# Differential attention: the sixteen meta-token keys' three high/low products stacked along the contraction of one matmul

A Trainium2 kernel in raw Bass, reviewed for correctness before it was run.

## The reference

~~~python
import math
import jax, jax.numpy as jnp
from jax import lax
import numpy as np
D_MODEL = 1024
BATCH = 1
SEQ = 512
DEPTH = 4
CHUNK = 64
N_META = 16
N_MIXERS = 3
N_POOL_LAYERS = (DEPTH + 2) // 3
N_DIFF_LAYERS = (DEPTH + 1) // 3
N_CONV_LAYERS = DEPTH // 3
POOL_WINDOWS = (2, 4, 8, 16)
POOL_GROUP = D_MODEL // len(POOL_WINDOWS)
DA_HEADS = 8
DA_HEAD_DIM = D_MODEL // (2 * DA_HEADS)
Q_BLOCK = 128
REL_BUCKETS = 32
REL_MAX_DIST = 128
CONV_WIDTH = 31
FFN_HIDDEN = ((8 * D_MODEL + 3 * 256 - 1) // (3 * 256)) * 256
RMS_EPS = 1e-6
LN_EPS = 1e-5
SUBLN_EPS = 1e-5
kernel_name = 'hybrid_pool_diffattn_conformer_trunk'
def rmsnorm(x, g, eps=RMS_EPS):
    xf = x.astype(jnp.float32)
    y = xf * lax.rsqrt(jnp.mean(xf * xf, axis=-1, keepdims=True) + eps)
    return (y * g.astype(jnp.float32)).astype(x.dtype)
def layernorm(x, g, b, eps=LN_EPS):
    xf = x.astype(jnp.float32)
    mu = jnp.mean(xf, axis=-1, keepdims=True)
    var = jnp.mean(jnp.square(xf - mu), axis=-1, keepdims=True)
    y = (xf - mu) * lax.rsqrt(var + eps)
    return (y * g.astype(jnp.float32) + b.astype(jnp.float32)).astype(x.dtype)
def chunk_id(pos):
    return jnp.where(pos < N_META, 0, 1 + (pos - N_META) // CHUNK)
def t5_bucket(rel):
    half = REL_BUCKETS // 2
    max_exact = half // 2
    offset = jnp.where(rel > 0, half, 0)
    n = jnp.abs(rel)
    log_ratio = jnp.log(jnp.maximum(n, 1).astype(jnp.float32) / max_exact) / math.log(REL_MAX_DIST / max_exact)
    large = jnp.minimum(max_exact + (log_ratio * (half - max_exact)).astype(jnp.int32), half - 1)
    return offset + jnp.where(n < max_exact, n, large)
def trailing_mean(xg, win):
    L = xg.shape[1]
    cs0 = jnp.pad(jnp.cumsum(xg.astype(jnp.float32), axis=1), ((0, 0), (1, 0), (0, 0)))
    lagged = jnp.pad(cs0, ((0, 0), (win, 0), (0, 0)))[:, 1:L + 1]
    count = jnp.minimum(jnp.arange(1, L + 1), win).astype(jnp.float32)[None, :, None]
    return (cs0[:, 1:] - lagged) / count
def pool_mixer(h, w, b, scale):
    B_, L, _ = h.shape
    groups = []
    for g, win in enumerate(POOL_WINDOWS):
        hg = h[..., g * POOL_GROUP:(g + 1) * POOL_GROUP]
        groups.append(trailing_mean(hg, win).astype(h.dtype) - hg)
    pooled = jnp.stack(groups, axis=2)
    mixed = jnp.einsum('blgc,gcd->blgd', pooled, w).reshape(B_, L, D_MODEL)
    return (mixed + b) * scale
def diff_attention(h, w_qkv, w_o, lq1, lk1, lq2, lk2, subln_g, rel_bias_table, lam_init):
    B_, L, _ = h.shape
    q, k, v = jnp.split(h @ w_qkv, 3, axis=-1)
    Lp = -(-L // Q_BLOCK) * Q_BLOCK
    pad = ((0, 0), (0, Lp - L), (0, 0))
    q = jnp.pad(q, pad).reshape(B_, Lp, DA_HEADS, 2, DA_HEAD_DIM)
    k = jnp.pad(k, pad).reshape(B_, Lp, DA_HEADS, 2, DA_HEAD_DIM)
    v = jnp.pad(v, pad).reshape(B_, Lp, DA_HEADS, 2 * DA_HEAD_DIM)
    f32 = jnp.float32
    lam = (jnp.exp(jnp.sum(lq1.astype(f32) * lk1.astype(f32)))
           - jnp.exp(jnp.sum(lq2.astype(f32) * lk2.astype(f32))) + lam_init)
    key_pos = jnp.arange(Lp, dtype=jnp.int32)
    key_chunk = chunk_id(key_pos)
    n_blk = Lp // Q_BLOCK
    qb = q.reshape(B_, n_blk, Q_BLOCK, DA_HEADS, 2, DA_HEAD_DIM).transpose(1, 0, 2, 3, 4, 5)
    scale = DA_HEAD_DIM ** -0.5
    def one_block(args):
        qi, blk = args
        q_pos = blk * Q_BLOCK + jnp.arange(Q_BLOCK, dtype=jnp.int32)
        s = jnp.einsum('bqhcd,bkhcd->bhcqk', qi, k).astype(f32) * scale
        bias = rel_bias_table.astype(f32)[t5_bucket(key_pos[None, :] - q_pos[:, None])]
        s = s + bias.transpose(2, 0, 1)[None, :, None]
        mask = key_chunk[None, :] <= chunk_id(q_pos)[:, None]
        p = jax.nn.softmax(jnp.where(mask, s, -jnp.inf), axis=-1)
        wts = p[:, :, 0] - lam * p[:, :, 1]
        return jnp.einsum('bhqk,bkhe->bqhe', wts.astype(v.dtype), v)
    o = lax.map(one_block, (qb, jnp.arange(n_blk, dtype=jnp.int32)))
    o = o.transpose(1, 0, 2, 3, 4).reshape(B_, Lp, DA_HEADS, 2 * DA_HEAD_DIM)[:, :L]
    o = rmsnorm(o, subln_g, SUBLN_EPS) * (1.0 - lam_init)
    return o.reshape(B_, L, D_MODEL) @ w_o
def conformer_conv(h, w_in, b_in, dw_w, dw_b, ln_g, ln_b, w_out, b_out):
    a, gate = jnp.split(h @ w_in + b_in, 2, axis=-1)
    u = a * jax.nn.sigmoid(gate)
    u = jnp.pad(u, ((0, 0), (CONV_WIDTH - 1, 0), (0, 0)))
    u = lax.conv_general_dilated(u, dw_w[:, None, :], window_strides=(1,), padding='VALID',
                                 dimension_numbers=('NWC', 'WIO', 'NWC'),
                                 feature_group_count=D_MODEL) + dw_b
    u = jax.nn.silu(layernorm(u, ln_g, ln_b))
    return u @ w_out + b_out
def swiglu_ffn(h, w_gate, w_up, w_down):
    return (jax.nn.silu(h @ w_gate) * (h @ w_up)) @ w_down
def _normal(k, shape, scale):
    return jax.random.normal(k, shape, jnp.float32) * scale
def setup_inputs(seed: int = 0) -> dict:
    key = jax.random.key(seed)
    ks = jax.random.split(key, 32)
    D, F = D_MODEL, FFN_HIDDEN
    return {
        'x': _normal(ks[0], (BATCH, SEQ, D), 1.0),
        'meta_tokens': _normal(ks[1], (N_META, D), 1.0),
        'norm_mix_g': 1.0 + _normal(ks[2], (DEPTH, D), 0.05),
        'norm_ffn_g': 1.0 + _normal(ks[3], (DEPTH, D), 0.05),
        'final_norm_g': 1.0 + _normal(ks[4], (D,), 0.05),
        'rel_bias_table': _normal(ks[5], (REL_BUCKETS, DA_HEADS), 0.5),
        'pool_w': _normal(ks[6], (N_POOL_LAYERS, len(POOL_WINDOWS), POOL_GROUP, POOL_GROUP), POOL_GROUP ** -0.5),
        'pool_b': _normal(ks[7], (N_POOL_LAYERS, D), 0.02),
        'pool_scale': 0.5 + _normal(ks[8], (N_POOL_LAYERS, D), 0.05),
        'attn_w_qkv': _normal(ks[9], (N_DIFF_LAYERS, D, 3 * D), D ** -0.5),
        'attn_w_o': _normal(ks[10], (N_DIFF_LAYERS, D, D), D ** -0.5),
        'attn_lambda_q1': _normal(ks[11], (N_DIFF_LAYERS, DA_HEAD_DIM), 0.1),
        'attn_lambda_k1': _normal(ks[12], (N_DIFF_LAYERS, DA_HEAD_DIM), 0.1),
        'attn_lambda_q2': _normal(ks[13], (N_DIFF_LAYERS, DA_HEAD_DIM), 0.1),
        'attn_lambda_k2': _normal(ks[14], (N_DIFF_LAYERS, DA_HEAD_DIM), 0.1),
        'attn_subln_g': 1.0 + _normal(ks[15], (N_DIFF_LAYERS, 2 * DA_HEAD_DIM), 0.05),
        'conv_w_in': _normal(ks[16], (N_CONV_LAYERS, D, 2 * D), D ** -0.5),
        'conv_b_in': _normal(ks[17], (N_CONV_LAYERS, 2 * D), 0.02),
        'conv_dw_w': _normal(ks[18], (N_CONV_LAYERS, CONV_WIDTH, D), CONV_WIDTH ** -0.5),
        'conv_dw_b': _normal(ks[19], (N_CONV_LAYERS, D), 0.02),
        'conv_ln_g': 1.0 + _normal(ks[20], (N_CONV_LAYERS, D), 0.05),
        'conv_ln_b': _normal(ks[21], (N_CONV_LAYERS, D), 0.02),
        'conv_w_out': _normal(ks[22], (N_CONV_LAYERS, D, D), D ** -0.5),
        'conv_b_out': _normal(ks[23], (N_CONV_LAYERS, D), 0.02),
        'ffn_w_gate': _normal(ks[24], (DEPTH, D, F), D ** -0.5),
        'ffn_w_up': _normal(ks[25], (DEPTH, D, F), D ** -0.5),
        'ffn_w_down': _normal(ks[26], (DEPTH, F, D), F ** -0.5),
    }
def reference(x, meta_tokens, norm_mix_g, norm_ffn_g, final_norm_g, rel_bias_table,
              pool_w, pool_b, pool_scale,
              attn_w_qkv, attn_w_o, attn_lambda_q1, attn_lambda_k1, attn_lambda_q2, attn_lambda_k2, attn_subln_g,
              conv_w_in, conv_b_in, conv_dw_w, conv_dw_b, conv_ln_g, conv_ln_b, conv_w_out, conv_b_out,
              ffn_w_gate, ffn_w_up, ffn_w_down):
    B_ = x.shape[0]
    meta = jnp.broadcast_to(meta_tokens[None].astype(x.dtype), (B_, N_META, D_MODEL))
    h = jnp.concatenate([meta, x], axis=1)
    for i in range(DEPTH):
        mixer, j = i % N_MIXERS, i // N_MIXERS
        y = rmsnorm(h, norm_mix_g[i])
        if mixer == 0:
            y = pool_mixer(y, pool_w[j], pool_b[j], pool_scale[j])
        elif mixer == 1:
            lam_init = 0.8 - 0.6 * math.exp(-0.3 * i)
            y = diff_attention(y, attn_w_qkv[j], attn_w_o[j], attn_lambda_q1[j], attn_lambda_k1[j],
                               attn_lambda_q2[j], attn_lambda_k2[j], attn_subln_g[j], rel_bias_table, lam_init)
        else:
            y = conformer_conv(y, conv_w_in[j], conv_b_in[j], conv_dw_w[j], conv_dw_b[j],
                               conv_ln_g[j], conv_ln_b[j], conv_w_out[j], conv_b_out[j])
        h = h + y
        h = h + swiglu_ffn(rmsnorm(h, norm_ffn_g[i]), ffn_w_gate[i], ffn_w_up[i], ffn_w_down[i])
    return rmsnorm(h[:, N_META:], final_norm_g)
_drawn_inputs = setup_inputs
def setup_inputs(seed=0):
    import zlib
    import numpy as np
    out = dict(_drawn_inputs(seed))
    spreads = {}
    factors = {'conv_b_in': 6.062, 'conv_dw_b': 3.624, 'conv_ln_b': 6.416, 'conv_b_out': 4.35}
    for name, (base, spread) in spreads.items():
        noise = np.random.default_rng([zlib.crc32(name.encode()), seed]).standard_normal(out[name].shape)
        drawn = base * np.exp(spread * noise) if base else spread * noise
        out[name] = __import__('jax').numpy.asarray(drawn.astype(out[name].dtype))
    for name, factor in factors.items():
        out[name] = (out[name] * factor).astype(out[name].dtype)
    return out
~~~

## The kernel before

This version passed the check below.

Parts that the change does not touch are left out, as marked.

~~~python
import math
from contextlib import ExitStack
import numpy as np
import concourse.bass as bass
from concourse import mybir
F32 = mybir.dt.float32
F32R = mybir.dt.float32r
I32 = mybir.dt.int32
ALU = mybir.AluOpType
ACT = mybir.ActivationFunctionType
ds = bass.ds
P = 128
D = 1024
SEQ = 512
META = 16
TOK = META + SEQ
HALF = TOK // 2
NB = D // P
PAIRS = NB // 2
NF = 2816 // P
HEADS = 8
HEAD_DIM = 64
BUCKETS = 32
MAX_DIST = 128
CHUNK = 64
TAPS = 31
TENSOR_TAPS = 15
LAST_TAPS = 20
UPAD = TAPS - 1
GROUP = P // 2
PLANE = 1 + (UPAD + TOK) // 2
WINDOWS = (2, 4, 8, 16)
EDGE = max(WINDOWS)
CUT = 2 * P
OVER = CUT - EDGE + 1
TILES = 5
LAST = 32
TILE_STARTS = (0, P, OVER, OVER + P, TOK - LAST)
TILE_ROWS = (P, P, P, TOK - LAST - OVER - P, LAST)
WIDE = TOK - CUT
BAND0 = TILE_STARTS[-1] - CUT
BAND_N = P + EDGE
FIRST0 = BAND0 + CUT - OVER + WIDE
LOW0 = FIRST0 + CUT
BANDS = LOW0 + EDGE
QT = SEQ // P
RMS_EPS, LN_EPS, SUBLN_EPS = 1e-6, 1e-5, 1e-5
LAM_INIT = 0.8 - 0.6 * math.exp(-0.3 * 1)
SLOT = 1024
SLOTS = 4
HEAD_F = 4
MID_PARTS = 3
LAST_PAIRS = 3
FFN_PAIRS = 2 * MID_PARTS + LAST_PAIRS
LAST_F = 2 * LAST_PAIRS
PRODUCTS = 7
SUB = SLOT // 2
(B11, B21, B22, T3, T1, T4, T2) = range(PRODUCTS)
SPILL = 512 - HALF - META
MASKED = -1e30
LOWEST = -3e38
RSQRT_SEED = 0x5F3759DF
CUBIC = math.sqrt(0.375)
DVE_TILES = 2
LN_SINGLE = 4
LN_SUMS = tuple(range(LN_SINGLE)) + tuple(range(LN_SINGLE, NB, 2))
REL0 = -(TOK - 1)
REL_N = P - REL0
REL_PITCH = 656
BIAS0 = META + 3 * P
(ROW_MIX, ROW_FFN, ROW_POOL_B, ROW_POOL_S, ROW_CONV_IN, ROW_DW, ROW_DWB, ROW_LNG, ROW_LNB,
 ROW_CONV_OUT, ROW_SUBLN) = 0, 4, 8, 10, 12, 14, 45, 46, 47, 48, 49
ROWS = 50
(R_POOL0, R_FFN0, R_ATTN, R_FFN1, R_CONV, R_LN, R_FFN2, R_POOL3, R_FFN3) = range(9)
SUMS_OF_ROWS = (R_POOL0,)
SUMS_OF_PAIRS = (R_LN,)
SUMS_OF_SQUARES = (R_FFN0, R_FFN2, R_FFN3)
(H_IN, H_POOL0, H_FFN0, H_ATTN, H_FFN1, H_CONV, H_FFN2, H_POOL3) = range(8)
(Y_POOL0, Y_FFN0, Y_ATTN, Y_FFN1, Y_CONV, Y_FFN2, Y_POOL3, Y_FFN3) = range(8)
SPREADS = (R_FFN0, R_ATTN, R_FFN1, R_CONV, R_LN, R_FFN2, R_FFN3)
# ... lines 81 to 120 left out
class Placer:
    def __init__(self, nc, offset, end):
        self.nc, self.offset, self.end = nc, offset, end
    def __call__(self, name, shape, dt=F32):
        tensor = self.nc.alloc_sbuf_tensor_at(name, shape, dt, offset=self.offset)
        self.offset += -(-4 * int(np.prod(shape[1:])) // 32) * 32
        assert self.offset <= self.end, (name, self.offset - self.end)
        return tensor
class Memory:
    def __init__(self, nc, ctx):
# ... lines 131 to 133 left out
        ctx.enter_context(nc.sbuf_tensor("arena", [P, words], F32))
# ... lines 135 to 190 left out
        self.up4 = new("up4", [P, 4, HALF])
        new = Placer(nc, keep, end)
        self.bias = new("bias", [P, HEADS * TOK])
        self.bias_cur = new("bias_cur", [P, TOK])
        self.q = new("q", [P, TOK])
        self.k = new("k", [P, TOK])
        self.v = new("v", [P, TOK])
        self.q_hi = new("q_hi", [P, TOK], F32R)
        self.q_lo = new("q_lo", [P, TOK], F32R)
        self.k_hi = new("k_hi", [P, TOK], F32R)
        self.k_lo = new("k_lo", [P, TOK], F32R)
        self.v_hi = new("v_hi", [P, 5, P], F32R)
        self.v_lo = new("v_lo", [P, 5, P], F32R)
        self.wt_hi = new("wt_hi", [P, QT - 1, QT * P], F32R)
        self.wt_lo = new("wt_lo", [P, QT - 1, QT * P], F32R)
        self.wtm_hi = new("wtm_hi", [META, 5, P], F32R)
        self.wtm_lo = new("wtm_lo", [META, 5, P], F32R)
        self.scores = new("scores", [P, 2, TOK])
        self.weights0 = new("weights0", [P, TOK])
        self.weights1 = new("weights1", [P, TOK])
        self.weights_meta = new("weights_meta", [P, P])
        self.o_raw = new("o_raw", [P, TOK])
        self.o_sq = self.sumsq
        self.o_diag = self.square
        row_maxima = new("row_maxima", [P, 8])
        self.row_max, self.row_max1, self.neg_max = (row_maxima[:, 2 * n:2 * n + 2] for n in range(3))
        row_sums = new("row_sums", [P, 16])
        self.row_sum, self.row_eps = row_sums[:, 0:10], row_sums[:, 10:15]
        self.row_ratio = row_maxima[:, 6:7]
        self.o_x = new("o_x", [P, 5])
        self.o_r = new("o_r", [P, 5])
        self.o_t = new("o_t", [P, 5])
# ... lines 223 to 388 left out
def trunk(nc, a, out):
# ... lines 390 to 392 left out
    with ctx:
        m = Memory(nc, ctx)
        s = Semaphores(lambda name: ctx.enter_context(nc.semaphore(name)))
        x_in = [ctx.enter_context(nc.semaphore(f"x_in{i}")) for i in range(TILES)]
        raw_in = [ctx.enter_context(nc.semaphore(f"raw_in{i}")) for i in range(SLOTS)]
        ps = ctx.enter_context(nc.psum_tensor("ps", [P, 8, 512], F32))
        rel_once = nc.dram_tensor("rel_once", [HEADS, REL_PITCH], F32, kind="Internal").ap()
        bands_dram = nc.dram_tensor("bands_scratch", [P, 4, BANDS], F32, kind="Internal").ap()
        rel_dram = nc.dram_tensor("rel_scratch", [HEADS, P, REL_PITCH], F32, kind="Internal").ap()
        def vec_col(row, block):
            return m.vec[:, ds(block * ROWS + row, 1)]
        def blk(t, d, t0=0, n=TOK):
# ... lines 405 to 676 left out
        def _(pe):
# ... lines 678 to 845 left out
            def out_layer(name, hn, x_hi, x_lo, split, per_round, ready, ready0, entry, t0=0, half=HALF):
                tile0 = first[name]
                per = per_round * len(split)
                def round_of(i, head):
                    for g in range(per_round):
# ... lines 851 to 856 left out
                        for c, n in enumerate(split):
                            t = tile0 + g * len(split) + c
                            pe.wait_ge(s.lo_ready, i * per + (t + 1))
                            for kk in range(n):
# ... lines 861 to 864 left out
                                k += 1
                            mm.then_inc(s.tile_used, 1)
                round_of(0, True)
                with pe.Fori(1, NB // per_round) as i:
                    round_of(i, False)
            def conv_out():
                tile0 = first["conv_out"]
                def part(g, k):
                    mm = chunk(2 * (g % 4), HALF, (tile0 + g) % SLOTS, k * P, operand(m.cv_hi, k, 0, HALF),
                               operand(m.cv_lo, k, 0, HALF), k == 0, k == NB - 1)
                    if k == NB - 1:
                        mm.then_inc(s.tile_used, 1)
                for g in range(4):
                    pe.wait_ge(s.lo_ready, tile0 + g + 1)
# ... lines 879 to 889 left out
            def ffn(layer, r, yn, hn, t0=0, half=HALF, pooled=None):
# ... lines 891 to 930 left out
                def part(i, j):
                    t = part0 + 4 * j
                    def block_of(d, k0, k1):
# ... lines 934 to 936 left out
                        if k1 == 4 and d % 2 == 1:
                            mm.then_inc(s.tile_used, 1)
                    mats = 2 * pair_of(layer, 2 * j)
                    for d in range(4):
# ... lines 941 to 963 left out
                def down():
                    done = pair_of(layer, FFN_PAIRS)
                    def block_of(d, k0, k1):
# ... lines 967 to 969 left out
                        if k1 == LAST_F:
                            mm.then_inc(s.tile_used, 1)
                    pe.wait_ge(s.mixed, done - 1)
                    for d in range(2):
# ... lines 974 to 1034 left out
            def project(h, par, c, k0, k1):
# ... lines 1036 to 1044 left out
                for k in range(k0, k1):
# ... lines 1046 to 1053 left out
                    if kk == (7 if c < 2 else 3):
                        mm.then_inc(s.tile_used, 1)
            def score(h, par, j):
                wait(pe, s.scores_read, h * 5 + j)
# ... lines 1058 to 1061 left out
                        for c in range(2):
                            rows = slice(c * HEAD_DIM, (c + 1) * HEAD_DIM)
                            mm = pe.matmul(ps[:, (4, proj_banks(par, 1))[part] + c, col:col + k1 - k0], q[rows, q0:q0 + P],
                                           k[rows, k0:k1], start=n == 0, stop=n == 2)
                mm.then_inc(s.scores_done, 1)
            def turn_weights(h, tiles_j):
                for n, j in enumerate(tiles_j):
                    w = (m.weights0, m.weights1)[j % 2]
                    pe.wait_ge(s.weights_ready, h * 5 + (j + 1))
                    for i in range(j + 1):
                        col = (i * len(tiles_j) + n) * P
                        pe.transpose(ps[:, 7, col:col + P], w[:, META + i * P:META + (i + 1) * P], m.ident[:, :])
                    mm = pe.transpose(ps[:, 6, n * P:(n + 1) * P], w[:, 0:P], m.ident[:, :])
                return mm
            def weights_times_v(h):
                parts = [(0, META, m.wtm_hi[:, 0:QT, :].rearrange("p j e -> p (j e)"),
                          m.wtm_lo[:, 0:QT, :].rearrange("p j e -> p (j e)"), 0)]
                for i in range(QT):
                    row, cols_i = (i, slice(i * P, QT * P)) if i < QT - 1 else (1, slice(0, P))
                    parts.append((i + 1, P, m.wt_hi[:, row, cols_i], m.wt_lo[:, row, cols_i], i * P))
                for n, (vi, rows, hi, lo, q0) in enumerate(parts):
                    for x, (v, w) in enumerate(((m.v_hi, hi), (m.v_hi, lo), (m.v_lo, hi))):
                        pe.matmul(ps[:, 4, q0:QT * P], v[0:rows, vi, :], w, start=n == 0 and x == 0,
                                  stop=n == QT and x == 2)
                for x, (v, w) in enumerate(((m.v_hi, m.wtm_hi), (m.v_hi, m.wtm_lo), (m.v_lo, m.wtm_hi))):
                    mm = pe.matmul(ps[:, 5, 0:META], v[0:META, 0, :], w[:, QT, 0:META], start=x == 0, stop=x == 2)
                mm.then_inc(s.pv_done, 1)
            def o_sums(h):
                pe.wait_ge(s.o_squares, h + 1)
                for n in range(QT + 1):
                    q0 = META + n * P if n < QT else 0
                    mm = pe.matmul(ps[:, 6, n:n + 1], m.o_sq[:, q0:q0 + P], m.ones[:, 0:1], start=True, stop=True)
                mm.then_inc(s.turned, 1)
            def spread_factors(h):
                pe.wait_ge(s.o_diagonal, h + 1)
                parts = ((0, DVE_TILES), (DVE_TILES, QT)) if isinstance(h, int) and h == HEADS - 1 else ((0, QT),)
                for n, (j0, j1) in enumerate(parts):
                    if n == 1:
                        pe.wait_ge(s.o_diag_rest, 1)
                    pe.matmul(ps[:, 7, j0 * P:j1 * P], m.ones[:, :], m.o_diag[:, j0 * P:j1 * P], start=True, stop=True)
                pe.matmul(ps[:, 6, 0:META], m.ones[0:META, :], m.o_diag[0:META, QT * P:TOK], start=True, stop=True)\
                    .then_inc(s.turned, 1)
            def turn_rows(rows, meta):
                for i, tile in enumerate(rows):
                    pe.transpose(ps[:, 7, i * P:(i + 1) * P], tile, m.ident[:, :])
                pe.transpose(ps[:, 6, 0:P], meta, m.ident[:, :]).then_inc(s.turned, 1)
            def banks67_free(h, what):
                wait(pe, s.turned_lo, turn_number(h, what))
            def attn_out(g, k):
                tile = first["attn_out"] + g
# ... lines 1112 to 1126 left out
                if k == HEADS - 1:
                    mm.then_inc(s.tile_used, 1)
            def turn_last_weights(h):
                banks67_free(h + 2, "w3")
                turn_weights(h, (3,))
                pe.wait_ge(s.weights_ready, h * 5 + 5)
                pe.transpose(ps[:, 6, P:2 * P], m.weights_meta[:, :], m.ident[:, :]).then_inc(s.turned, 1)
            def attention_step(h, par, proj, mid, old):
                h1, h2 = h - 1, h - 2
# ... lines 1136 to 1152 left out
                if old:
                    if mid:
                        pe.wait_ge(s.scores_read, h1 * 5 + 1)
                    pe.wait_ge(s.turned_lo, turn_number(h, "w3") + 1)
                    weights_times_v(h2)
                if mid:
# ... lines 1159 to 1197 left out
            def attention_end():
                h2 = HEADS - 1
                turn_last_weights(h2)
                for k in range(HEADS - 4, HEADS - 2):
                    attn_out(1, k)
                pe.wait_ge(s.turned_lo, turn_number(HEADS + 1, "w3") + 1)
                weights_times_v(h2)
                for g in range(2):
# ... lines 1206 to 1268 left out
        def ahead(name, n_groups, per_group, rounds):
            t0 = first[name]
            def tiles_of(last, g):
                shift = (rounds - 1) * (n_groups // rounds) * per_group if last else 0
                base = t0 + 2 + g * per_group
# ... lines 1274 to 1277 left out
        def _(act):
            def split_hi(t, i, per, n):
# ... lines 1280 to 1283 left out
                if t >= SLOTS:
                    act.wait_ge(s.tile_used, i * per + (t - SLOTS + 1))
                act.activation(m.w_hi[:, slot, 0:n], m.w_raw[:, slot, 0:n], ACT.Copy).then_inc(s.hi_ready, 1)
            def y_hi(d, hn, yn, row, t0, n):
                act.wait_ge(s.h_ready, d + (NB * hn + 1))
                act.activation(blk(m.y_hi, d, t0, n), blk(m.h, d, t0, n), ACT.Copy, scale=vec_col(row, d))\
# ... lines 1290 to 1297 left out
            def rounds(name, groups, per_group, n_rounds, epilogue, peel=False, early=0, given=None, negate=False):
                tiles_of = ahead(name, groups, per_group, n_rounds)
                per_round = groups // n_rounds
                def one(i, last, ahead=0):
                    for g in range(per_round):
                        for t, n in given[g] if last and given and g in given else tiles_of(last, g):
# ... lines 1304 to 1313 left out
                one(n_rounds - 1, True)
            def pool_layer(name, which, r, y_in, hn, yn, row):
                tile0 = first[name]
                if name == "pool0":
# ... lines 1318 to 1335 left out
                for i in range(TILES):
                    if i < TILES - 1:
                        act.wait_ge(s.z_done, (TILES - 1) * which + i + 1)
                    else:
                        act.wait_ge(s.tile_used, tile0 + 4)
                    base, n = 2 * (i % 4), TILE_ROWS[i]
                    act.activation(m.z_hi[0:n, i, :].rearrange("p (b n) -> p b n", b=2), ps[0:n, base:base + 2, :],
                                   ACT.Copy, scale=m.tok_r[0:n, i:i + 1]).then_inc(s.z_hi_ready, 1)
                    if i in (1, 2) and name == "pool0":
                        add_bias(i - 1)
# ... lines 1346 to 1354 left out
                if name == "pool0":
                    act.wait_ge(s.rel_ready, 1)
                    act.dma_start(rel_once, m.rel[:, :]).then_inc(s.rel_once_out, 16)
            def ffn(layer, hn, yn, row, t0=0, n=TOK):
                f0, hw = HEAD_F * layer, n // 2
                part0, down0 = first[f"part{layer}"], first[f"down{layer}"]
# ... lines 1361 to 1371 left out
                def operands_hi(i, q, kind, step, j=None):
                    mat = matrix_of(layer, q, kind)
                    hi = ring[kind][0]
                    if step == 1:
                        for slot in ((0, 1) if kind == "gate" else (2, 3)):
                            act.wait_ge(raw_in[slot], i * 48 + raw_count(layer, q))
                        if j is not None:
                            act.wait_ge(s.tile_used, i * 4 + (part0 + 4 * j + 2))
                        elif kind == "gate":
                            act.wait_ge(s.products, i * 28 + (14 * pair_of(layer, q) - 7))
# ... lines 1382 to 1384 left out
                    elif step == 2:
                        if j is not None:
                            act.wait_ge(s.tile_used, i * 4 + (part0 + 4 * j + 3))
                        act.wait_ge(s.sums_ready, i * 4 + (mat + 1))
                        src, sub = raw_of(kind, 2, 4), 3
                    else:
                        if j is not None:
                            act.wait_ge(s.tile_used, i * 4 + (part0 + 4 * j + 4))
                        src, sub = raw_of(kind, 0, 2), 5
                    n_sub = 3 if step == 1 else 2
                    act.activation(hi[:, sub * SUB:(sub + n_sub) * SUB], src, ACT.Copy).then_inc(s.op_hi, 1)
                def tile_hi(i, j, c):
                    act.wait_ge(raw_in[c], i * 48 + (part0 // 4 + j + 1 + pair_of(layer, 2 * j)) * 16)
# ... lines 1398 to 1464 left out
                rows = P if j < QT else META
                keys = META + (j + 1) * P if j < QT else META
                act.wait_ge(s.scores_read, h * 5 + (j + 1))
                for c in range(2):
                    e = act.activation(m.scores[0:rows, c, 0:keys], m.scores[0:rows, c, 0:keys], ACT.Exp,
                                       bias=m.neg_max[0:rows, c:c + 1], accum_out=m.row_sum[0:rows, 5 * c + j:5 * c + j + 1])
                e.then_inc(s.exps_ready, 1)
            def weights_hi(h, what, j0, j1):
                act.wait_ge(s.turned, turn_number(h, what) + 1)
                n, last = j1 + 1 - j0, j1 + 1 + (j1 == 3)
                keys = min(j1 + 1, QT - 1)
                act.activation(m.wt_hi[:, 0:keys, j0 * P:(j1 + 1) * P],
                               ps[:, 7, 0:keys * n * P].rearrange("p (i e) -> p i e", e=n * P), ACT.Copy)
                if j1 == QT - 1:
                    act.activation(m.wt_hi[:, 1, 0:P], ps[:, 7, keys * P:QT * P], ACT.Copy)
                act.activation(m.wtm_hi[:, j0:last, :],
                               ps[0:META, 6, 0:(last - j0) * P].rearrange("p (j e) -> p j e", e=P), ACT.Copy)\
                   .then_inc(s.turned_hi, 1)
            def copy_rows(h):
                act.wait_ge(s.pv_done, h + 1)
                wait(act, s.o_lo_ready, h)
                wait(act, s.o_guessed, h)
                act.activation(m.o_raw[:, META:], ps[:, 4, 0:SEQ], ACT.Copy)
                act.activation(m.o_raw[:, 0:META], ps[:, 5, 0:META], ACT.Copy).then_inc(s.o_copied, 1)
                act.wait_ge(s.o_copied, h + 1)
                act.activation(m.o_sq[:, :], m.o_raw[:, :], ACT.Square).then_inc(s.o_squares, 1)
            def rest_of_diagonal():
                act.wait_ge(s.o_rooted, 1)
                act.activation(m.o_diag[0:META, QT * P:TOK], m.ident[0:META, 0:META], ACT.Copy,
                               scale=m.o_r[0:META, QT:QT + 1])
                for j in range(DVE_TILES, QT):
                    e = act.activation(m.o_diag[:, j * P:(j + 1) * P], m.ident[:, :], ACT.Copy, scale=m.o_r[:, j:j + 1])
                e.then_inc(s.o_diag_rest, 1)
# ... lines 1498 to 1500 left out
            def attention_step(h, proj, mid, old):
                h1, h2 = h - 1, h - 2
                t0 = first["attn"]
                if not (isinstance(h, int) and h <= 2):
                    o_hi(h - 3)
                if old:
                    weights_hi(h, "w3", 3, 3)
                if proj:
                    split_hi(t0 + 2, h, 4, 512)
                elif mid:
                    split_hi(first["attn_out"] + 2, 0, 0, SLOT)
                if mid:
                    exponentials(h1, 0)
                if old:
                    copy_rows(h2)
                if mid:
                    act.wait_ge(s.turned, turn_number(h, "v") + 1)
                    act.activation(m.v_hi[:, 1:, :], ps[:, 7, :].rearrange("p (j e) -> p j e", j=QT), ACT.Copy)
                    act.activation(m.v_hi[0:META, 0, :], ps[0:META, 6, 0:P], ACT.Copy).then_inc(s.turned_hi, 1)
                if proj:
                    split_hi(t0 + 3, h, 4, 512)
                elif mid:
                    split_hi(first["attn_out"] + 3, 0, 0, SLOT)
                if mid:
                    exponentials(h1, 1)
                if proj:
                    split_hi(t0 + 4, h, 4, SLOT)
                if mid:
                    exponentials(h1, 2)
                if mid:
                    weights_hi(h, "w01", 0, 1)
                if proj:
                    split_hi(t0 + 5, h, 4, SLOT)
                if mid:
                    exponentials(h1, 3)
                if proj:
                    wait(act, s.scores_done, h * 5)
                    for c, (hi, x) in enumerate(((m.q_hi, m.q), (m.k_hi, m.k))):
                        act.wait_ge(s.qkv_read, h * 3 + (c + 1))
                        act.activation(hi[:, :], x[:, :], ACT.Copy).then_inc(s.qk_hi_ready, 1)
                if mid:
                    weights_hi(h, "w2", 2, 2)
# ... lines 1543 to 1548 left out
                act.wait_ge(x_in[i], 32 if i == 0 else 16)
                e = act.activation(m.row_squares[0:n, i, :], m.x_rows[0:n, i, :], ACT.Square,
                                   accum_out=m.tok_x[0:n, i:i + 1])
            e.then_inc(s.token_sums, 1)
            for t in range(2):
                split_hi(t, 0, 0, cols[t])
            pool_layer("pool0", 0, R_POOL0, Y_POOL0, H_POOL0, Y_FFN0, ROW_FFN + 0)
            act.wait_ge(s.lam_sums, 1)
            act.activation(m.lam_s[:, 2:4], m.lam_s[:, 0:2], ACT.Exp).then_inc(s.lam_exps, 1)
            act.wait_ge(s.bands_out, 16)
            act.wait_ge(s.rel_once_out, 16)
            act.dma_start(rel_dram, rel_once.rearrange("h (o n) -> h o n", o=1).to_broadcast([HEADS, P, REL_PITCH]))\
                .then_inc(s.rel_out, 16)
            ffn(0, H_FFN0, Y_ATTN, ROW_MIX + 1)
            attention_step(0, True, False, False)
            attention_step(1, True, True, False)
            attention_step(2, True, True, True)
            with act.Fori(3, HEADS) as h:
                attention_step(h, True, True, True)
            attention_step(HEADS, False, True, True)
            attention_step(HEADS + 1, False, False, True)
            rounds("attn_out", NB, 1, 2, lambda d: y_hi(d, H_ATTN, Y_FFN1, ROW_FFN + 1, 0, TOK), True, 2)
            ffn(1, H_FFN1, Y_CONV, ROW_MIX + 2)
            def conv_gate(c):
                par = conv_parity[0] % 2
                conv_parity[0] += 1
                wait(act, s.conv_done, c - 1)
                if not (isinstance(c, int) and c < 2):
                    swap_odd(c - 2, par)
                for tap in range(tensor_taps(c)):
                    for dst, w in ((m.tap_hi, m.vec_hi), (m.tap_lo, m.vec_lo)):
# ... lines 1580 to 1593 left out
            conv_parity = [0]
            act.wait_ge(s.tile_used, first["conv_in"])
            act.activation(m.vec_hi[:, :], m.vec[:, :], ACT.Copy).then_inc(s.vec_hi_ready, 1)
            for t in (m.tap_hi, m.tap_lo):
# ... lines 1598 to 1633 left out
        def _(dve):
            def split_lo(t, i, per, n):
# ... lines 1636 to 1639 left out
                dve.tensor_tensor(m.w_lo[:, slot, 0:n], m.w_raw[:, slot, 0:n],
                                  m.w_hi[:, slot, 0:n].bitcast(F32), ALU.subtract).then_inc(s.lo_ready, 1)
            def y_lo(d, yn, row, t0, n):
                dve.wait_ge(s.y_hi_ready, d + (NB * yn + 1))
                dve.scalar_tensor_tensor(out=blk(m.y_lo, d, t0, n), in0=blk(m.h, d, t0, n), scalar=vec_col(row, d),
# ... lines 1645 to 1693 left out
            def rounds(name, groups, per_group, n_rounds, epilogue, before=None, early=0, first_part=None, given=None,
                       split=True):
                tiles_of = ahead(name, groups, per_group, n_rounds)
                per_round = groups // n_rounds
                def one(i, last, head=False):
                    for g in range(per_round):
                        if first_part and early:
# ... lines 1701 to 1716 left out
                one(n_rounds - 1, True)
            def pool_layer(name, which, r, yn, hn, row):
                tile0 = first[name]
                def add_windows(d):
# ... lines 1721 to 1762 left out
                y_lo(NB - 1, yn, row, 0, TOK)
            def out_rounds(name, per_group, n_rounds, half, t0, bank_bias, yn, row, sets=(0, 4), early=0, given=None,
                           before_low=None):
                def add(d):
                    t = first[name]
                    dve.wait_ge(s.tile_used, d * per_group + (t + per_group))
                    base = sets[parity[0] % len(sets)]
                    parity[0] += 1
# ... lines 1771 to 1784 left out
            def ffn(layer, r, yn, row, t0=0, half=HALF):
# ... lines 1786 to 1796 left out
                def factor_lo(nth, first_t, n_t, src):
                    dve.wait_ge(s.t_hi_ready, 4 * layer + nth)
                    at = (slice(None), slice(first_t, first_t + n_t) if n_t > 1 else first_t, slice(None), slice(0, hw))
                    dve.tensor_tensor(m.t_lo[at], src, m.t_hi[at].bitcast(F32), ALU.subtract).then_inc(s.t_ready, 1)
                def factors_first():
                    low, high = x_blocks(True, hw), x_blocks(False, hw)
# ... lines 1803 to 1806 left out
                def factors_second():
# ... lines 1808 to 1811 left out
                    dve.tensor_tensor(high[:, 0], high[:, 0], high[:, 1], ALU.subtract)
                    dve.tensor_tensor(low[:, 0], high[:, 1], low[:, 0], ALU.subtract).then_inc(s.x_made, 1)
                def pair(f):
                    base = 4 * (parity[0] % 2)
                    parity[0] += 1
                    r2 = halves(m.rstd[:, t0:t0 + n], half)
                    dve.wait_ge(s.tile_used, f * 2 + (first[f"up{layer}"] + 2))
                    dve.tensor_tensor(halves(m.gate[:, 0:n], half), banks(base, half), r2, ALU.mult)\
                       .then_inc(s.gate_ready, 1)
# ... lines 1821 to 1830 left out
                    dve.tensor_tensor(blk(m.hid_lo, f, t0, n), m.hid[:, 0:n], blk(m.hid_hi, f, t0, n).bitcast(F32),
                                      ALU.subtract).then_inc(s.hidden_ready, 1)
                def first_sum(i, q, kind):
                    for slot in ((0, 1) if kind == "gate" else (2, 3)):
# ... lines 1835 to 1844 left out
                def other_sums(i, q, kind):
# ... lines 1846 to 1849 left out
                    s2 = raw_of(kind, 2, 3).rearrange("p (o c) -> p o c", o=1).to_broadcast([P, 2, SUB])
                    dve.tensor_tensor(two, two, s2, ALU.subtract).then_inc(s.sums_ready, 1)
                def prepare(i, q, kind):
                    first_sum(i, q, kind)
# ... lines 1854 to 1882 left out
                def mixed_lo(i, q, b):
                    dve.wait_ge(s.mixed_hi, i * 2 + (pair_of(layer, q) + 1))
                    dve.tensor_tensor(hid_pair(m.hid_lo, b, t0, hw), four(m.up4, hw),
                                      hid_pair(m.hid_hi, b, t0, hw).bitcast(F32), ALU.subtract).then_inc(s.mixed, 1)
                def product_pair(i, q, b, begin, second, third):
                    if b:
# ... lines 1889 to 1909 left out
                def add_part(i, j, c):
                    dve.wait_ge(s.tile_used, i * 4 + (part0 + 4 * j + c + 1))
                    hd = m.h[:, 2 * c * TOK:(2 * c + 2) * TOK].rearrange("p (d t) -> p d t", d=2)[:, :, t0:t0 + n]
                    if half == SEQ:
# ... lines 1914 to 1952 left out
                if layer == 3:
                    for c in range(SLOTS, LAST_F):
                        at = slice((c - SLOTS) * SLOT, (c - SLOTS + 1) * SLOT)
                        dve.wait_ge(s.hi_ready, down0 + c + 1)
                        dve.tensor_tensor(m.y_lo[:, at], m.w_raw[:, (down0 + c) % SLOTS, :], m.y_hi[:, at].bitcast(F32),
                                          ALU.subtract).then_inc(s.lo_ready, 1)
                    return
                if layer != 2:
# ... lines 1961 to 1999 left out
                                         op0=ALU.mult, op1=ALU.add).then_inc(s.weights_ready, 1)
                if j == QT:
                    wait(dve, s.o_guessed, h)
                    dve.scalar_tensor_tensor(out=m.row_eps[:, :], in0=m.row_sum[:, 0:5], scalar=SUBLN_EPS,
                                             in1=m.row_sum[:, 0:5], op0=ALU.mult, op1=ALU.mult)
            def weights_lo(h, what, j0, j1):
                dve.wait_ge(s.turned_hi, split_number(h, what) + 1)
                n, last = j1 + 1 - j0, j1 + 1 + (j1 == 3)
                keys = min(j1 + 1, QT - 1)
                at = (slice(None), slice(0, keys), slice(j0 * P, (j1 + 1) * P))
                dve.tensor_tensor(m.wt_lo[at], ps[:, 7, 0:keys * n * P].rearrange("p (i e) -> p i e", e=n * P),
                                  m.wt_hi[at].bitcast(F32), ALU.subtract)
                if j1 == QT - 1:
                    dve.tensor_tensor(m.wt_lo[:, 1, 0:P], ps[:, 7, keys * P:QT * P], m.wt_hi[:, 1, 0:P].bitcast(F32),
                                      ALU.subtract)
                dve.tensor_tensor(m.wtm_lo[:, j0:last, :],
                                  ps[0:META, 6, 0:(last - j0) * P].rearrange("p (j e) -> p j e", e=P),
                                  m.wtm_hi[:, j0:last, :].bitcast(F32), ALU.subtract).then_inc(s.turned_lo, 1)
            def guess_factors(h, step):
                dve.wait_ge(s.turned, turn_number(step, "sums") + 1)
                dve.scalar_tensor_tensor(out=m.o_x[:, :], in0=ps[:, 6, 0:QT + 1], scalar=1.0 / P,
                                         in1=m.row_eps[:, :], op0=ALU.mult, op1=ALU.add).then_inc(s.turned_lo, 1)
                if isinstance(h, int) and h == HEADS - 1:
                    dve.wait_ge(s.o_diagonal, h)
                rsqrt_seed(m.o_x[:, :], m.o_r[:, :]).then_inc(s.o_guessed, 1)
                if not (isinstance(h, int) and h == HEADS - 1):
                    return
                rsqrt_steps(m.o_x[:, :], m.o_r[:, :], m.o_t[:, :])
                dve.drain().then_inc(s.o_rooted, 1)
                for j in range(DVE_TILES):
                    e = dve.tensor_scalar(m.o_diag[:, j * P:(j + 1) * P], m.ident[:, :], m.o_r[:, j:j + 1], None, ALU.mult)
                e.then_inc(s.o_diagonal, 1)
            def norm_rows(h, step):
# ... lines 2033 to 2035 left out
                dve.scalar_tensor_tensor(out=m.o_raw[:, 0:META], in0=ps[:, 6, 0:META], scalar=m.sub_gain[:, 0:1],
                                         in1=m.o_raw[:, 0:META], op0=ALU.mult, op1=ALU.mult)\
                   .then_inc(s.turned_lo, 1)
                dve.drain().then_inc(s.o_normed, 1)
            def o_lo(h):
                dve.wait_ge(s.o_hi_ready, h + 1)
                dve.tensor_tensor(blk(m.o_lo, h), m.o_raw[:, :], blk(m.o_hi, h).bitcast(F32), ALU.subtract)\
                   .then_inc(s.o_lo_ready, 1)
            def read_projection(h, par, c, x, scale):
                dve.wait_ge(s.tile_used, h * 4 + (first["attn"] + (1, 2, 4)[c]))
                dve.scalar_tensor_tensor(out=halves(x[:, :]), in0=banks(proj_banks(par, c), HALF), scalar=scale,
                                         in1=halves(m.rstd[:, :]), op0=ALU.mult, op1=ALU.mult)\
                   .then_inc(s.qkv_read, 1)
            def attention_step(h, par, proj, mid, old):
# ... lines 2050 to 2057 left out
                if proj:
                    split_lo(t0 + 2, h, 4, 512)
                elif mid:
                    split_lo(first["attn_out"] + 2, 0, 0, SLOT)
                if mid:
                    combine(h1, 0)
                if proj:
                    if isinstance(h, int) and h == 0:
                        rstd_of(R_ATTN, RMS_EPS)
                    dve.drain()
                    read_projection(h, par, 0, m.q, HEAD_DIM ** -0.5)
                if mid:
                    dve.wait_ge(s.turned_hi, split_number(h, "v") + 1)
                    dve.tensor_tensor(m.v_lo[:, 1:, :], ps[:, 7, :].rearrange("p (j e) -> p j e", j=QT),
                                      m.v_hi[:, 1:, :].bitcast(F32), ALU.subtract)
                    dve.tensor_tensor(m.v_lo[0:META, 0, :], ps[0:META, 6, 0:P], m.v_hi[0:META, 0, :].bitcast(F32),
                                      ALU.subtract).then_inc(s.turned_lo, 1)
                    row_maxima(h1, par, 1)
                if proj:
                    split_lo(t0 + 3, h, 4, 512)
                elif mid:
                    split_lo(first["attn_out"] + 3, 0, 0, SLOT)
                if old:
                    guess_factors(h2, h)
                if mid:
                    combine(h1, 1)
                    row_maxima(h1, par, 2)
                if proj:
                    split_lo(t0 + 4, h, 4, SLOT)
                    read_projection(h, par, 1, m.k, 1.0)
                if mid:
                    weights_lo(h, "w01", 0, 1)
# ... lines 2090 to 2156 left out
            def conv_block(c):
# ... lines 2158 to 2160 left out
                r2 = halves(m.rstd[:, :])
                dve.wait_ge(s.tile_used, c * 2 + (first["conv_in"] + 2))
                dve.tensor_tensor(halves(m.cv_gate[:, :]), banks(base + 2, HALF), r2, ALU.mult)\
                   .then_inc(s.pairs_read, 1)
# ... lines 2165 to 2171 left out
                for n, tap in enumerate(range(tensor_taps(c), TAPS)):
# ... lines 2173 to 2182 left out
                    if n == 3:
                        dve.wait_ge(s.u_hi_ready, c + 1)
                        dve.tensor_tensor(m.u_lo[:, par, :, 1:PLANE], m.cv_u[:, :].rearrange("p (i b) -> p b i", b=2),
                                          m.u_hi[:, par, :, 1:PLANE].bitcast(F32),
                                          ALU.subtract).then_inc(s.u_lo_ready, 1)
                    if n == 5 and not (isinstance(c, int) and c == 0):
                        add_products(c - 1, 1 - par)
# ... lines 2190 to 2238 left out
INPUTS = """x meta_tokens norm_mix_g norm_ffn_g final_norm_g rel_bias_table pool_w pool_b pool_scale
# ... lines 2240 to 2242 left out
def kernel(**inputs):
# ... lines 2244 to 2247 left out
    for name in INPUTS:
        arrays[f"in_{name}"] = np.ascontiguousarray(inputs[name])
        a[name] = nc.dram_tensor(f"in_{name}", arrays[f"in_{name}"].shape, F32, kind="ExternalInput").ap()
    out = nc.dram_tensor("out_rows_dram", (1, SEQ, D), F32, kind="ExternalOutput").ap()
# ... lines 2252 to 2255 left out
~~~

## The change

The weights-times-values step takes three split float32r products (high·high, high·low, low·high) for the sixteen meta keys, each on only 16 contraction rows. The change puts the three operand pairs in strips at partitions 0, 32 and 64 of one 80-row stack, so a single matmul adds all three. `wtm` holds high, low, high weights, and plane 0 of `v_hi` holds high, high, low values. The rows between the strips are zeroed once, before the first head's values are split. This saves four matmuls per head and one SBUF tensor.

~~~diff
--- before.py
+++ after.py
@@ -56,8 +56,10 @@
 PRODUCTS = 7
 SUB = SLOT // 2
 (B11, B21, B22, T3, T1, T4, T2) = range(PRODUCTS)
 SPILL = 512 - HALF - META
+STRIP = 32
+STACK = 2 * STRIP + META
 MASKED = -1e30
 LOWEST = -3e38
 RSQRT_SEED = 0x5F3759DF
 CUBIC = math.sqrt(0.375)
@@ -202,10 +204,9 @@
         self.v_hi = new("v_hi", [P, 5, P], F32R)
         self.v_lo = new("v_lo", [P, 5, P], F32R)
         self.wt_hi = new("wt_hi", [P, QT - 1, QT * P], F32R)
         self.wt_lo = new("wt_lo", [P, QT - 1, QT * P], F32R)
-        self.wtm_hi = new("wtm_hi", [META, 5, P], F32R)
-        self.wtm_lo = new("wtm_lo", [META, 5, P], F32R)
+        self.wtm = new("wtm", [STACK, 5, P], F32R)
         self.scores = new("scores", [P, 2, TOK])
         self.weights0 = new("weights0", [P, TOK])
         self.weights1 = new("weights1", [P, TOK])
         self.weights_meta = new("weights_meta", [P, P])
@@ -1073,20 +1074,17 @@
                         pe.transpose(ps[:, 7, col:col + P], w[:, META + i * P:META + (i + 1) * P], m.ident[:, :])
                     mm = pe.transpose(ps[:, 6, n * P:(n + 1) * P], w[:, 0:P], m.ident[:, :])
                 return mm
             def weights_times_v(h):
-                parts = [(0, META, m.wtm_hi[:, 0:QT, :].rearrange("p j e -> p (j e)"),
-                          m.wtm_lo[:, 0:QT, :].rearrange("p j e -> p (j e)"), 0)]
+                v_strips = m.v_hi[0:STACK, 0, :]
+                pe.matmul(ps[:, 4, 0:QT * P], v_strips, m.wtm[:, 0:QT, :].rearrange("p j e -> p (j e)"), start=True,
+                          stop=False)
                 for i in range(QT):
                     row, cols_i = (i, slice(i * P, QT * P)) if i < QT - 1 else (1, slice(0, P))
-                    parts.append((i + 1, P, m.wt_hi[:, row, cols_i], m.wt_lo[:, row, cols_i], i * P))
-                for n, (vi, rows, hi, lo, q0) in enumerate(parts):
+                    hi, lo = m.wt_hi[:, row, cols_i], m.wt_lo[:, row, cols_i]
                     for x, (v, w) in enumerate(((m.v_hi, hi), (m.v_hi, lo), (m.v_lo, hi))):
-                        pe.matmul(ps[:, 4, q0:QT * P], v[0:rows, vi, :], w, start=n == 0 and x == 0,
-                                  stop=n == QT and x == 2)
-                for x, (v, w) in enumerate(((m.v_hi, m.wtm_hi), (m.v_hi, m.wtm_lo), (m.v_lo, m.wtm_hi))):
-                    mm = pe.matmul(ps[:, 5, 0:META], v[0:META, 0, :], w[:, QT, 0:META], start=x == 0, stop=x == 2)
-                mm.then_inc(s.pv_done, 1)
+                        pe.matmul(ps[:, 4, i * P:QT * P], v[:, i + 1, :], w, start=False, stop=i == QT - 1 and x == 2)
+                pe.matmul(ps[:, 5, 0:META], v_strips, m.wtm[:, QT, 0:META], start=True, stop=True).then_inc(s.pv_done, 1)
             def o_sums(h):
                 pe.wait_ge(s.o_squares, h + 1)
                 for n in range(QT + 1):
                     q0 = META + n * P if n < QT else 0
@@ -1476,11 +1474,12 @@
                 act.activation(m.wt_hi[:, 0:keys, j0 * P:(j1 + 1) * P],
                                ps[:, 7, 0:keys * n * P].rearrange("p (i e) -> p i e", e=n * P), ACT.Copy)
                 if j1 == QT - 1:
                     act.activation(m.wt_hi[:, 1, 0:P], ps[:, 7, keys * P:QT * P], ACT.Copy)
-                act.activation(m.wtm_hi[:, j0:last, :],
-                               ps[0:META, 6, 0:(last - j0) * P].rearrange("p (j e) -> p j e", e=P), ACT.Copy)\
-                   .then_inc(s.turned_hi, 1)
+                for at in (2 * STRIP, 0):
+                    e = act.activation(m.wtm[at:at + META, j0:last, :],
+                                       ps[0:META, 6, 0:(last - j0) * P].rearrange("p (j e) -> p j e", e=P), ACT.Copy)
+                e.then_inc(s.turned_hi, 1)
             def copy_rows(h):
                 act.wait_ge(s.pv_done, h + 1)
                 wait(act, s.o_lo_ready, h)
                 wait(act, s.o_guessed, h)
@@ -1515,9 +1514,11 @@
                     copy_rows(h2)
                 if mid:
                     act.wait_ge(s.turned, turn_number(h, "v") + 1)
                     act.activation(m.v_hi[:, 1:, :], ps[:, 7, :].rearrange("p (j e) -> p j e", j=QT), ACT.Copy)
-                    act.activation(m.v_hi[0:META, 0, :], ps[0:META, 6, 0:P], ACT.Copy).then_inc(s.turned_hi, 1)
+                    for at in (STRIP, 0):
+                        e = act.activation(m.v_hi[at:at + META, 0, :], ps[0:META, 6, 0:P], ACT.Copy)
+                    e.then_inc(s.turned_hi, 1)
                 if proj:
                     split_hi(t0 + 3, h, 4, 512)
                 elif mid:
                     split_hi(first["attn_out"] + 3, 0, 0, SLOT)
@@ -1560,8 +1561,12 @@
             act.dma_start(rel_dram, rel_once.rearrange("h (o n) -> h o n", o=1).to_broadcast([HEADS, P, REL_PITCH]))\
                 .then_inc(s.rel_out, 16)
             ffn(0, H_FFN0, Y_ATTN, ROW_MIX + 1)
             attention_step(0, True, False, False)
+            act.wait_ge(s.tile_used, first["attn"])
+            for t in (m.wtm[:, :, :], m.v_hi[0:STACK, 0:1, :]):
+                zero = m.ident[0:STACK, :].rearrange("p (o c) -> p o c", o=1).to_broadcast(list(t.shape))
+                act.activation(t, zero, ACT.Copy, scale=0.0)
             attention_step(1, True, True, False)
             attention_step(2, True, True, True)
             with act.Fori(3, HEADS) as h:
                 attention_step(h, True, True, True)
@@ -2011,11 +2016,11 @@
                                   m.wt_hi[at].bitcast(F32), ALU.subtract)
                 if j1 == QT - 1:
                     dve.tensor_tensor(m.wt_lo[:, 1, 0:P], ps[:, 7, keys * P:QT * P], m.wt_hi[:, 1, 0:P].bitcast(F32),
                                       ALU.subtract)
-                dve.tensor_tensor(m.wtm_lo[:, j0:last, :],
+                dve.tensor_tensor(m.wtm[STRIP:STRIP + META, j0:last, :],
                                   ps[0:META, 6, 0:(last - j0) * P].rearrange("p (j e) -> p j e", e=P),
-                                  m.wtm_hi[:, j0:last, :].bitcast(F32), ALU.subtract).then_inc(s.turned_lo, 1)
+                                  m.wtm[0:META, j0:last, :].bitcast(F32), ALU.subtract).then_inc(s.turned_lo, 1)
             def guess_factors(h, step):
                 dve.wait_ge(s.turned, turn_number(step, "sums") + 1)
                 dve.scalar_tensor_tensor(out=m.o_x[:, :], in0=ps[:, 6, 0:QT + 1], scalar=1.0 / P,
                                          in1=m.row_eps[:, :], op0=ALU.mult, op1=ALU.add).then_inc(s.turned_lo, 1)
@@ -2069,10 +2074,10 @@
                 if mid:
                     dve.wait_ge(s.turned_hi, split_number(h, "v") + 1)
                     dve.tensor_tensor(m.v_lo[:, 1:, :], ps[:, 7, :].rearrange("p (j e) -> p j e", j=QT),
                                       m.v_hi[:, 1:, :].bitcast(F32), ALU.subtract)
-                    dve.tensor_tensor(m.v_lo[0:META, 0, :], ps[0:META, 6, 0:P], m.v_hi[0:META, 0, :].bitcast(F32),
-                                      ALU.subtract).then_inc(s.turned_lo, 1)
+                    dve.tensor_tensor(m.v_hi[2 * STRIP:STACK, 0, :], ps[0:META, 6, 0:P],
+                                      m.v_hi[0:META, 0, :].bitcast(F32), ALU.subtract).then_inc(s.turned_lo, 1)
                     row_maxima(h1, par, 1)
                 if proj:
                     split_lo(t0 + 3, h, 4, 512)
                 elif mid:
~~~

## The check

The check is the build for the chip, then a run in the instruction-level simulator with its race detector on. The run must end, and the outputs must be finite and agree with the reference within bounds. The ways it can end:

A. it passes
B. a data race: two accesses to the same memory (SBUF, PSUM or DRAM) that nothing orders, a PSUM bank conflict among them
C. a semaphore race: a wait that different increments can meet, or an increment or clear that is not ordered with a wait and can change what the wait sees
D. deadlock or hang: instructions wait on each other for ever, whether the build finds the cycle, the simulator stops, or the run times out
E. NaN or inf turns up in an output or on the way
F. wrong values: finite, but they differ from the reference by more than the check allows
G. a read of memory that was never written or still holds another tile's data, or an access out of bounds
H. the build refuses the kernel: no space, an operand or instruction that the hardware rules do not allow, or a check of the builder such as low-precision accumulation
I. the chip stops the program with an error

## The review, before the run

**Strip pairing.** ACT copies the weights' high part to `wtm` rows 64..79 and 0..15 (`for at in (2 * STRIP, 0)`). DVE writes the low part to rows 32..47. For values, ACT fills `v_hi` plane 0 at rows 32..47 and 0..15, and DVE writes the low part at 64..79. Contracting over 80 rows gives v_hi·w_hi + v_hi·w_lo + v_lo·w_hi, the same three terms as before. Both low parts subtract the copy at rows 0..15, and the second ACT copy rounds the same PSUM data identically.

**Gap rows.** Rows 16..31 and 48..63 have no per-head writer. The new activation covers all five planes of `wtm` and plane 0 of `v_hi`, rows 0..79, with `scale=0.0` on the finite identity. Later writes to `v_hi[:, 1:, :]` miss plane 0, so the gaps stay zero over all eight heads. Rows 80..127 of plane 0 are never read.

**Zeroing against FFN 0, which shares the arena.** It waits for `tile_used >= first["attn"]`. ACT has already passed stronger waits in step 0. `split_hi(t0 + 5, ...)` needs `first["attn"] + 2`, and the q/k copies need `qkv_read` 1 and 2, which DVE gives after its FFN work. PE and DVE are therefore past FFN 0, and the wait cannot hang. The identity was long since used by PE for work ACT has waited on.

**Zeroing against the first strips.** ACT writes the zeros and the later strips in program order. DVE writes only after `turned_hi`, and PE reads only after `turned_lo`, so both follow the zeroing. ACT's write-after-write with no self-wait is the thinnest ordering here, but the queue is in order and other activations lie between.

**Reuse across heads.** In step h, `copy_rows(h2)` waits `pv_done >= h2 + 1` before ACT writes the next `v_hi` and the "w01"/"w2" planes. DVE's strip writes follow `turned_hi`. "w3" writes planes 3 and 4 after the previous step's `pv_done`. PE starts `weights_times_v` only after the "w3" `turned_lo`. The new strips inherit these edges.

**Increment counts.** Each two-copy loop increments `turned_hi` once, on its last activation. The DVE replacements keep one `turned_lo` each, and `pv_done` still rises once per head. No later count shifts.

**PSUM.** Bank 4 opens with `start=True` over all 512 columns. The twelve following matmuls accumulate into suffixes, and the last one stops. Bank 5 is a single start-and-stop matmul over 16 columns. ACT's extra read of bank 6 precedes `turned_hi`, and PE refills banks 6 and 7 only after `turned_lo`.

**Shapes and operand rules.** K = 80 starts at partition 0 on both operands, M = 128 and N = 512 or 16. Strip outputs start at 32 or 64 with 16 rows. Each DVE subtract has one PSUM and one SBUF input, both at partition 0. The Trainium skill's VectorE page restricts two SBUF inputs in different quadrants, which does not occur here. Every strip and zero is written through a float32r tensor.

**Memory.** `wtm` keeps the old `wtm_hi` offset. `scores` and everything after it move down 2560 bytes (5 × 128 × 4), so the arena end check only gets easier. Their first writes in attention and last reads before FFN 1 are ordered by phase, as far as the shown code tells.

**Initialisation.** Plane `QT` of `wtm` gets its strips from the "w3" pass (`last` = 5), so the 16-column read is fully written. `v_lo` plane 0 is now neither written nor read.

**Least trusted place.** The early zeroing of arena memory deserves least trust, together with the shifted overlay of `scores` through `o_t`, because the other phases' layout is not fully visible.

A 87%, B 5%, C 1%, D 1%, E 1%, F 2%, G 1%, H 2%, I 0%

Forecast: A

## The result

The version failed with a data race.

~~~text
RaceCondition: Single-core race (core 0)
WRITE(v_hi_100) without proper synchronization with prior op WRITE(v_hi_100) which is Activation instruction #203, but this WRITE is only synchronized with Activation instructions through #201.
Prior Instruction I-13312 : ACT Activation out=[dt.float32r@v_hi_100_set:[[640, 80], [1, 128]]] in=[dt.float32@ident_55_set:[[128, 80], [1, 128]], 0, 0, 0] func=ActivationFunctionType.Copy 
Current Instruction I-13321 : ACT Activation out=[dt.float32r@v_hi_100_set+20480:[[640, 16], [1, 128]]] in=[dt.float32@ps_set+3072:[[4096, 16], [1, 128]], 0, 1, 0] func=ActivationFunctionType.Copy 
~~~

## The repair

A later version passed the same check. Against the failing version:

~~~diff
--- before.py
+++ after.py
@@ -1560,18 +1560,19 @@
             act.wait_ge(s.rel_once_out, 16)
             act.dma_start(rel_dram, rel_once.rearrange("h (o n) -> h o n", o=1).to_broadcast([HEADS, P, REL_PITCH]))\
                 .then_inc(s.rel_out, 16)
             ffn(0, H_FFN0, Y_ATTN, ROW_MIX + 1)
             attention_step(0, True, False, False)
             act.wait_ge(s.tile_used, first["attn"])
             for t in (m.wtm[:, :, :], m.v_hi[0:STACK, 0:1, :]):
                 zero = m.ident[0:STACK, :].rearrange("p (o c) -> p o c", o=1).to_broadcast(list(t.shape))
                 act.activation(t, zero, ACT.Copy, scale=0.0)
+            act.drain()
             attention_step(1, True, True, False)
             attention_step(2, True, True, True)
             with act.Fori(3, HEADS) as h:
                 attention_step(h, True, True, True)
             attention_step(HEADS, False, True, True)
             attention_step(HEADS + 1, False, False, True)
             rounds("attn_out", NB, 1, 2, lambda d: y_hi(d, H_ATTN, Y_FFN1, ROW_FFN + 1, 0, TOK), True, 2)
             ffn(1, H_FFN1, Y_CONV, ROW_MIX + 2)
             def conv_gate(c):
~~~

## Why

**The fault.** The change adds two zeroing activations between `attention_step(0, True, False, False)` and `attention_step(1, True, True, False)`. They end in `act.activation(t, zero, ACT.Copy, scale=0.0)` and carry no `then_inc`. In step 1, ACT writes part of the same bytes again, at the strips of plane 0 of `v_hi`. Nothing waits for the zeroing to complete in between.

**Reading the message.** The prior instruction has output `[[640, 80], [1, 128]]` on `v_hi` and input from `ident`. A row of `v_hi` is 5 × 128 = 640 elements, so this is plane 0 over 80 partitions. That is the second trip of `for t in (m.wtm[:, :, :], m.v_hi[0:STACK, 0:1, :])`.

The current instruction starts at +20480 = 32 × 640, which is partition 32. It covers 16 partitions and reads `ps` at 3072 = 6 × 512, which is bank 6. That is `act.activation(m.v_hi[at:at + META, 0, :], ps[0:META, 6, 0:P], ACT.Copy)` with `at = STRIP`, the first value in `for at in (STRIP, 0)`. The strip lies inside the zeroed 80 rows. `attention_step(1, ...)` is the first step with `mid` true, so this code first runs there.

**Why the existing waits do not help.** The tool says the write is synchronised with Activation instructions only through #201, while the zeroing is #203. An engine learns that its own earlier compute work is complete only when an increment by that work, or by later compute work of the same engine, comes back to it through a wait, or when it has drained.

Between the two writes in step 1, ACT waits at `act.wait_ge(s.scores_read, h * 5 + (j + 1))` and at `act.wait_ge(s.turned, turn_number(h, "v") + 1)`, and `split_hi` holds waits too. By the message, none of these reaches back past #201. The last activations visible in step 0 are the q and k copies that raise `qk_hi_ready`. Taking #201 as the k copy, #202 as the `wtm` zeroing and #203 as the `v_hi` zeroing fits the numbers, but lines are left out and this is an inference.

`act.wait_ge(s.tile_used, first["attn"])` stands before the zeroing. It orders the zeroing after older work and says nothing of the zeroing's own completion.

The per-head strip writes are different. Their `turned_hi` leads to DVE's `turned_lo`, then to PE's `pv_done`, and back to ACT in `copy_rows`. The zeroing sits outside that loop.

**The repair.** The single added line `act.drain()` removes the race. A drain waits for the engine to go idle, so both zeroing writes are complete before step 1 starts. That is a real completion order, not a silencing of the check, and the later version passed. No other line changes.

**Not settled.** The printed message names one race. The zeroing of `wtm` has the same form, with its first strip writes later in step 1, at "w01". DVE's `split_lo(t0 + 2, ...)` precedes `row_maxima(h1, par, 2)` in its order, so a later `scores_read` may already carry an ACT increment raised after the zeroing. No run shows whether `wtm` would also have been reported. Signalling the last zeroing and waiting on that semaphore in ACT should serve as well as the drain (not run).

## On a chip

Nothing shown settles it. The Trainium skill's PSUM page calls ScalarE's queue strict FIFO, and its VectorE page measures stale same-engine reads without a semaphore, but neither measures two ScalarE writes to the same bytes. Here a split copy, two exponentials and the copy of the other `v_hi` planes lie between them, so harm looks unlikely; a zero that did land late would wipe a strip and give wrong attention values.

## The review in hindsight

The review found the exact pair and then dismissed it: "ACT's write-after-write with no self-wait is the thinnest ordering here, but the queue is in order and other activations lie between." It assumed that issue order on one engine counts as ordering for the race detector, and left B at 5%.

The kernel's own code argued against that. `copy_rows` raises `s.o_copied` and then has ACT itself run `act.wait_ge(s.o_copied, h + 1)` before the `Square` that reads `o_raw`. DVE has `dve.drain().then_inc(s.o_rooted, 1)` and a bare `dve.drain()` before `read_projection`. Those are read-after-write or similar cases, but they show that same-engine order is made explicit in these places.

With that rule in hand, the next step was to look for an increment on the zeroing. There is none, and the review named no wait in step 1 that carries a later ACT increment back before the strip write.

"The new strips inherit these edges" holds from head to head. It does not cover the one-off zeroing. The review did name the zeroing as least trusted, but for the arena overlay rather than for its own overwriting.

## What to carry to other kernels

When a change adds a one-off fill of a buffer that the same engine later overwrites in part, treat the two writes as unordered until a completion is seen. Look for an increment on the fill, or on a later compute instruction of that engine (a nop's increment, with no covering wait or drain before it, is not a completion signal), that returns through a wait before the second write; where there is none, add a drain or a semaphore wait. For a fill by DMA, a wait for the full count on its own completion semaphore serves. Program order on one engine did not satisfy the race detector, even with other instructions of that engine in between. Check one-off setup separately from the steady loop, whose semaphore cycle may not cover it.
